# A change to a kernel

A Trainium2 kernel in raw Bass. Each change is traced through the code before it is run; then its result is given, and at the end why.

## The inputs

From the reference program:

~~~python
D_MODEL = 1024
BATCH = 1
SEQ = 512
DEPTH = 1
HEAD_DIM = 64
SB_HEADS = (D_MODEL // 2) // HEAD_DIM
DIFF_HEADS = (D_MODEL // 2) // (2 * HEAD_DIM)
SB_WIDTH = SB_HEADS * HEAD_DIM
DIFF_WIDTH = DIFF_HEADS * 2 * HEAD_DIM
MIX_WIDTH = SB_WIDTH + DIFF_WIDTH
IN_WIDTH = 3 * MIX_WIDTH
D_FF = -(-8 * D_MODEL // (3 * 256)) * 256
Q_BLOCK = 128
ROPE_THETA = 10000.0
NORM_EPS = 1e-6
SUBLN_EPS = 1e-5
N_META = 16
CHUNK = 128
PAD = CHUNK - N_META
CONF_WIDTH = D_MODEL
CONF_KERNEL = 31
SSM_INNER = 2 * D_MODEL
SSM_HEAD_DIM = 64
SSM_HEADS = SSM_INNER // SSM_HEAD_DIM
SSM_GROUPS = 4
SSM_STATE = 128
SSM_CONV = 7
XBC_WIDTH = SSM_INNER + 2 * SSM_GROUPS * SSM_STATE
N_BRANCHES = 2
N_EXPERTS = 16
CAPACITY_FACTOR = 2
EXPERT_FF = 2 * D_MODEL
OFF_CONF = 0
OFF_Z = OFF_CONF + 2 * CONF_WIDTH
OFF_XBC = OFF_Z + SSM_INNER
OFF_DT = OFF_XBC + XBC_WIDTH
OFF_GATE = OFF_DT + 2 * SSM_HEADS
IN_WIDTH_2 = OFF_GATE + N_BRANCHES * D_MODEL
EPS = 1e-6
_drawn_inputs = setup_inputs
def setup_inputs(seed=0):
    out = dict(first_inputs(seed))
    for name, value in second_inputs(seed + 1).items():
        if name != "x":
            out[name + "_2"] = value
    return out
def setup_inputs(seed=0):
    import zlib
    import numpy as np
    out = dict(_drawn_inputs(seed))
    spreads = {}
    factors = {'diff_q_norm_g': 3.395,
     'diff_k_norm_g': 3.938,
     'lambda_q1': 8.0,
     'diff_subln_g': 3.678,
     'ffn_norm_g': 3.42,
     'w_norm_mix_2': 3.529,
     'b_conf_dw_2': 4.931,
     'conf_ln_g_2': 6.998,
     'conf_ln_b_2': 7.933,
     'b_ssm_conv_2': 4.201,
     'ssm_d_2': 8.0,
     'w_ssm_norm_2': 6.086,
     'w_norm_ffn_2': 5.038,
     'w_norm_final_2': 2.958}
    for name, (base, spread) in spreads.items():
        noise = np.random.default_rng([zlib.crc32(name.encode()), seed]).standard_normal(out[name].shape)
        drawn = base * np.exp(spread * noise) if base else spread * noise
        out[name] = __import__('jax').numpy.asarray(drawn.astype(out[name].dtype))
    for name, factor in factors.items():
        out[name] = (out[name] * factor).astype(out[name].dtype)
    return out
~~~

## The kernel

This version passes the check below. Parts that the changes do not touch are left out, as marked.

~~~python
import math
from contextlib import ExitStack
import concourse.bass as bass
import numpy as np
from concourse import mybir
F32, F32R, U32 = mybir.dt.float32, mybir.dt.float32r, mybir.dt.uint32
ALU = mybir.AluOpType
ACT = mybir.ActivationFunctionType
AX_X = mybir.AxisListType.X
P = 128
D = 1024
DT = D // P
SEQ = 512
META = 16
T2 = SEQ + META
HT = T2 // 2
# ... lines 17 to 21 left out
CONF_TAPS, SSM_TAPS = 31, 7
INNER, GROUPS, STATE, HEADS = 2048, 4, 128, 32
GH = HEADS // GROUPS
# ... lines 25 to 28 left out
OFF_DT = OFF_C + GROUPS * STATE
OFF_GATE = OFF_DT + 2 * HEADS
EXPERTS, EFF = 16, 2048
EFT = EFF // P
CAP = 2 * T2 // EXPERTS
CHUNKS = [(c * P, min(P, T2 - c * P)) for c in range(-(-T2 // P))]
NC = len(CHUNKS)
# ... lines 36 to 40 left out
RING = 4
ERING = 8
# ... lines 43 to 48 stand in the diff
TOPK_ROUNDS = -(-CAP // 8)
PARAMS = {}
CONSTS = {}
def _columns(table, sizes):
    at = 0
# ... lines 54 to 57 left out
N_PARAMS = _columns(PARAMS, [
# ... lines 59 to 64 left out
def program(nc, inp, out):
    ctx = ExitStack()
    with ctx:
        def sb(name, shape):
            return ctx.enter_context(nc.sbuf_tensor(name, shape, F32))
        sems = {}
        def S(name):
            if name not in sems:
                sems[name] = ctx.enter_context(nc.semaphore(name))
            return sems[name]
        H = sb("H", [P, DT, T2])
        consts = sb("consts_sb", [P, N_CONSTS])
# ... lines 77 to 83 stand in the diff
        arena = before.enter_context(nc.sbuf_tensor("arena", [P, AR], F32))
        ring = before.enter_context(nc.sbuf_tensor("ring", [P, RING, SLOT], F32))
# ... lines 86 to 93 left out
        proj_.enter_context(nc.sbuf_tensor("below_slot_0", [P, DT * T2 + AR], F32))
# ... lines 95 to 97 left out
        ctx.enter_context(nc.sbuf_tensor("below_experts", [P, DT * T2 + E_AT], F32))
        ER = ctx.enter_context(nc.sbuf_tensor("expert_ring", [P, ERING, SLOT], F32))
# ... lines 100 to 102 left out
        def views(of, sizes):
            at, cuts = 0, []
# ... lines 105 to 117 left out
        PS = ctx.enter_context(nc.psum_tensor("PS", [P, 8, 512], F32))
        fr_dram = nc.dram_tensor("ssd_sums", [2 * HEADS, T2], F32).ap()
# ... lines 120 to 125 stand in the diff
            for shape in sizes:
                n = int(np.prod(shape))
                v = arena[:, at:at + n]
                if len(shape) == 2:
                    v = v.rearrange("p (a b) -> p a b", a=shape[0])
                if len(shape) == 3:
                    v = v.rearrange("p (a b c) -> p a b c", a=shape[0], b=shape[1])
                views.append(v)
                at += n
            assert at <= AR, at
            return views
        def C(name, n=P):
            return consts[:, CONSTS[name]:CONSTS[name] + n]
        def pcol(name, i=0):
            return par[:, PARAMS[name] + i:PARAMS[name] + i + 1]
# ... lines 141 to 146 left out
        def tok(ap, T):
            return ap if T <= 512 else ap.rearrange("p (h n) -> p h n", h=2)
        Z, SP, QK, V, MIX, ROPE = area([(3, 1280), (2, 1280), (16, SEQ), (QB, D), (DT, SEQ), (2, SEQ)])
        COS, SIN = ROPE[:, 0, :], ROPE[:, 1, :]
        scr = arena[:, 0:6400]
        PR = scr[:, 0:2048].rearrange("p (b c n) -> p b c n", b=2, c=2)
        DA = scr[:, 2048:3072].rearrange("p (b n) -> p b n", b=2)
# ... lines 154 to 163 stand in the diff
        FR = [[ring[:, 2 * b + d, 3072:4096].rearrange("p (h n) -> p h n", h=GH) for d in range(2)]
# ... lines 165 to 170 stand in the diff
        FG = arena[:, 0:D]
        FIN = ER[:, 0, :].rearrange("p (c n) -> p c n", c=4)
        AFS = small[:, 128:130]
        loads = []
        def block(kind, index, *parts):
            at, put = 0, []
            for k, n in parts:
                put.append((at, k, n))
                at += k * n
            assert at <= SLOT
            name = (kind, *index)
            loads.append((name, put, at, inp[f"w_{kind}"][FLAT[kind](*index)]))
# ... lines 183 to 186 left out
        for b in range(FFT // 2):
            block("gu", (b,), (DT, 256), (DT, 256))
        for b in range(4):
# ... lines 190 to 208 stand in the diff
        N_DENSE = len(loads)
        where = {name: n for n, (name, *_) in enumerate(loads)}
# ... lines 211 to 228 left out
        def expert_landed(eng, pair, i):
            eng.wait_ge(S(f"expert_ring{i % ERING}"), pair * 48 + 16 * (i // ERING + 1))
        def slot(name, part=0):
            at, k, n = loads[where[name]][1][part]
            return ring[:, slot_of[where[name]], at:at + k * n].rearrange("p (k n) -> p k n", k=k)
# ... lines 234 to 250 left out
        def raw(p):
            name, part, k0, n, m = pieces[p]
# ... lines 253 to 261 left out
        def freed(tag):
            b, n = order[tag]
            return S(f"freed{b}"), n
        def got(eng, tag):
            eng.wait_ge(*filled(tag))
        def free(ins, tag):
            return ins.then_inc(S(f"freed{order[tag][0]}"), 1)
        def bank(tag):
            return order[tag][0]
        def chain(eng, name):
            n = [0]
            def link(ins):
                n[0] += 1
                ins.then_inc(S(name), 1)
# ... lines 276 to 283 stand in the diff
            sq_base[nm], used_base[nm] = a, b_
            a += K
            b_ += K - 1
        NORM = {x[0]: x for x in NORMS}
# ... lines 288 to 290 left out
        def _(pe):
# ... lines 292 to 298 left out
            def fill(ins, tag):
                ins.then_inc(S(f"filled{order[tag][0]}"), 1)
            def arrived(name):
                pe.wait_ge(S(f"ring{slot_of[where[name]]}"), landed[name])
# ... lines 303 to 311 left out
            def norm_sum(nm, banks):
                _, K, T, *_ = NORM[nm]
                open_(nm, *banks)
                for k in range(K):
                    pe.wait_ge(S("sq_ready"), sq_base[nm] + k + 1)
                    for i, (lo, hi) in enumerate(halves(T)):
                        last = nc.tensor.matmul(PS[:, banks[i], 0:hi - lo], ones, SQ[:, k % 2, lo:hi],
                                                start=(k == 0), stop=(k == K - 1))
                    if k < K - 1:
                        last.then_inc(S("sq_used"), 1)
                fill(last, nm)
# ... lines 323 to 501 left out
            for b in range(4):
                for kh in range(2):
                    for mm in range(2):
                        tag = ("dn", 2 * b + mm)
                        bank = 2 * (b % 3) + mm
# ... lines 507 to 515 left out
            pe.wait_ge(S("u_ready"), u_base["n3"] + DT)
# ... lines 517 to 519 left out
            pair = [0]
            def proj(tag, w, cols, name):
                b = 2 * (pair[0] % 2)
                pair[0] += 1
                dense(tag, (b, b + 1), DT, T2, lambda k: w[:, k, cols], lambda k: U[:, k, :], reads=name)
            def xbc(g, i, j):
                name = ("xbc", g, i)
                arrived(name)
                if j < 2:
# ... lines 529 to 536 stand in the diff
                for c, (t0, n) in enumerate(CHUNKS):
                    last = nc.tensor.transpose(PS[0:n, 4 + part, c * 64:c * 64 + 64], DTF[0:64, src, t0:t0 + n],
# ... lines 539 to 553 left out
            for c, (t0, n) in enumerate(CHUNKS):
                for d, tri in enumerate((upper, lower)):
# ... lines 556 to 564 stand in the diff
                open_(("tr", g, t), 4, 5)
                for c, (t0, n) in enumerate(CHUNKS):
# ... lines 567 to 575 left out
            for g in range(GROUPS):
                tiles = [(i, j) for i in range(2) for j in range(3)]
                for t, (i, j) in enumerate(tiles):
                    if t >= 2 or (g > 0 and t == 1):
# ... lines 580 to 586 stand in the diff
                for s, c in enumerate(range(NC - 1, 0, -1)):
# ... lines 588 to 593 left out
                    arrived(name)
                    proj(("zt", 4 * g + s), slot(name), slice((s % 2) * P, (s % 2) * P + P), name)
                for c, (t0, n) in enumerate(CHUNKS):
# ... lines 597 to 604 stand in the diff
                        turn_y(g, c - 1)
# ... lines 606 to 615 left out
                    pe.wait_ge(S("m_ready"), NC * g + c + 1)
# ... lines 617 to 632 left out
            def out_dense(kind, m, src, K, per):
                name = (kind, m // per)
                arrived(name)
                w = slot(name)
                n = triple[0] % 3
# ... lines 638 to 663 stand in the diff
                out_dense("out", m, MG, DT, 4)
            norm_sum("n6", (6, 7))
            pe.wait_ge(S("u_ready"), u_base["n6"] + DT)
# ... lines 667 to 762 left out
        def _(act):
            A = nc.scalar.activation
            link = chain(act, "act_chain")
            def squares(nm, src):
                _, K, T, *_ = NORM[nm]
                for k in range(K):
                    if k >= 2:
                        act.wait_ge(S("sq_used"), used_base[nm] + k - 1)
                    A(SQ[:, k % 2, 0:T], src(k), ACT.Square).then_inc(S("sq_ready"), 1)
            def root(nm, banks, R=RS):
                _, K, T, scale, eps, _ = NORM[nm]
                got(act, nm)
                free(A(tok(R[:, 0:T], T), ps(banks, T), ACT.Sqrt, bias=pcol(eps), scale=scale), nm)
# ... lines 776 to 794 left out
            for p in range(24):
                b, m = divmod(p, 4)
                if IN_KINDS[b] != "v":
                    got(act, ("in", b, m))
                    at = {0: 0, 1: 4, 3: 8, 4: 12}[b] + m
# ... lines 800 to 830 left out
            for n in range(DIFF_HEADS * QB + 2):
                if n < DIFF_HEADS * QB:
# ... lines 833 to 838 left out
                    for c in range(2):
                        ins = A(PR[:, n % 2, c, 0:(qb + 1) * P], PS[:, b0 + c, 0:(qb + 1) * P], ACT.Exp,
# ... lines 841 to 870 left out
            def ffn_high(p):
# ... lines 872 to 875 left out
                A(split(0, p), raw(p), ACT.Copy).then_inc(S("fw_high"), 1)
            def hidden_high(m):
                act.wait_ge(*freed(("up", m)))
                A(GX[:, 0, m, :], RS[:, 0:SEQ], ACT.Copy).then_inc(S("gx_high"), 1)
# ... lines 880 to 897 left out
            for m in range(DT):
                act.wait_ge(*freed(("dn", m)))
                if m >= 2:
                    act.wait_ge(S("sq_used"), used_base["n3"] + m - 1)
# ... lines 902 to 909 left out
            A(small[0:64, 32:33], par[0:64, PARAMS["a_log"]:PARAMS["a_log"] + 1], ACT.Exp).then_inc(S("dt_parts"), 1)
            A(DTF[0:64, 2, :], DTF[0:64, 2, :], ACT.Ln, bias=par[0:64, PARAMS["one"]:PARAMS["one"] + 1]).then_inc(S("dt_parts"), 1)
            def conv_tile(g, t):
                got(act, ("xb", g, t))
                i = 6 * g + t
                if i >= 2:
# ... lines 916 to 923 stand in the diff
            act.wait_ge(*freed("FR"))
            act.dma_start(fr_dram, DTF[0:64, 3, :]).then_inc(S("fr_out"), 16)
            act.wait_ge(S("w2_arg"), 2)
            for i, (n, cs) in enumerate(((P, slice(0, 4)), (META, slice(4, 5)))):
                A(EF[0:n, cs, :], FT[0:n, cs, :], ACT.Exp).then_inc(S("ssd_exp"), 1)
# ... lines 929 to 934 stand in the diff
                if i >= 2:
# ... lines 936 to 939 left out
            def conv_silu(g, t):
# ... lines 941 to 943 left out
                co = CO[:, (6 * g + t) % 2, :]
                if t in (2, 5):
                    if g > 0:
                        got(act, ("of", g - 1, NC - 1))
                        act.wait_ge(S("m_ready"), NC * g)
                    ins = A(BF if t == 2 else CF, CO[:, (6 * g + t) % 2, :], ACT.Silu, bias=pcol("ssm_b", j))
                else:
                    ins = A(co, co, ACT.Silu, bias=pcol("ssm_b", j))
                ins.then_inc(S("conv_ready"), 1)
            def take_turned(g, t):
                tag = ("tr", g, t)
                got(act, tag)
                if g > 0:
                    got(act, ("yt", g - 1, NC - 1))
                dst = BT if t == 2 else XS[:, :, XS_AT[t] * P:XS_AT[t] * P + P]
                link(A(dst[:, 0:4, :], PS[:, 4, :].rearrange("p (c n) -> p c n", c=4), ACT.Copy))
                free(A(dst[0:META, 4, :], PS[0:META, 5, 0:P], ACT.Copy), tag)
            XS_AT = {0: 0, 1: 1, 3: 2, 4: 3}
            for g in range(GROUPS):
                for t in range(6):
                    if g > 0 or t >= 2:
                        conv_tile(g, t)
                    if t >= 1:
# ... lines 967 to 975 stand in the diff
                    tag = ("zt", 4 * g + s)
                    got(act, tag)
                    b = bank(tag)
                    free(A(tok(YT[:, 4 * g + s, :], T2), PS[:, b:b + 2, 0:HT], ACT.Silu), tag)
                for c, (t0, n) in enumerate(CHUNKS):
# ... lines 981 to 1027 stand in the diff
                    act.wait_ge(S("sq_used"), used_base["n6"] + m - 1)
                A(SQ[:, m % 2, :], H[:, m, :], ACT.Square).then_inc(S("sq_ready"), 1)
            root("n6", (6, 7))
            for c, (t0, n) in enumerate(CHUNKS):
                act.wait_ge(S("lg_max"), NC)
                ins = A(AFF[0:n, c, :], PS[0:n, 0, c * EXPERTS:(c + 1) * EXPERTS], ACT.Exp,
                        bias=small[0:n, 48 + c:49 + c], accum_out=small[0:n, 56 + c:57 + c])
                if c < NC - 1:
                    ins.then_inc(S("aff_exp"), 1)
# ... lines 1037 to 1049 left out
            def take_x(e):
                act.wait_ge(S("x_turned"), e + 1)
                A(XG[:, 0:4, :], PS[:, 1, 0:4 * CAP].rearrange("p (k n) -> p k n", k=4), ACT.Copy).then_inc(S("xg_ready"), 1)
            def expert(e, first=False, take_next=True):
                for h in range(2):
# ... lines 1055 to 1063 left out
                    A(HGM[:, h, :, :], PS[:, 3 * h, :].rearrange("p (j n) -> p j n", j=4), ACT.Copy).then_inc(S("hgm_ready"), 1)
# ... lines 1065 to 1072 left out
                A(YT1[0:LEFT, :], PS[QUAD:QUAD + LEFT, 7, :], ACT.Copy).then_inc(S("left_moved"), 1)
# ... lines 1074 to 1086 left out
        def _(dve):
            V_ = nc.vector
            link = chain(dve, "dve_chain")
            MUL, ADD, SUB = ALU.mult, ALU.add, ALU.subtract
# ... lines 1091 to 1130 left out
            def rope_norm(j):
                dve.wait_ge(*freed(("rn", j)))
                R = MIX[:, j, :]
# ... lines 1134 to 1196 left out
            for h in range(DIFF_HEADS):
                dve.wait_ge(*freed(("sl", h)))
                R = QK[:, h, :]
# ... lines 1200 to 1232 left out
            V_.scalar_tensor_tensor(DTF[0:64, 0, :], DTF[0:64, 1, :], 0.0, DTF[0:64, 2, :], ALU.max, ADD).then_inc(S("dt_done"), 1)
# ... lines 1234 to 1244 left out
            for n, cs in ((P, slice(0, 4)), (META, slice(4, 5))):
                lo, hi = cs.start * 64, cs.stop * 64
                k = cs.stop - cs.start
                ins = V_.tensor_copy(FT[0:n, cs, :], PS[0:n, 6, lo:hi].rearrange("p (c n) -> p c n", c=k))
# ... lines 1249 to 1253 left out
                ins = V_.tensor_tensor(W2[0:n, cs, :], ET[0:n, cs, :], FT[0:n, cs, :], SUB)
                ins.then_inc(S("w2_arg"), 1)
            dve.wait_ge(S("ssd_exp"), 5)
            link(V_.tensor_tensor(W2[:, 0:4, :], W2[:, 0:4, :], DTT[:, 0:4, :], MUL))
            V_.tensor_tensor(W2[0:META, 4, :], W2[0:META, 4, :], DTT[0:META, 4, :], MUL).then_inc(S("w2_ready"), 1)
# ... lines 1259 to 1262 left out
            def gate_y(g, c):
# ... lines 1264 to 1267 left out
                yv = YT[:, 4 * g:4 * g + 4, t0:t0 + n]
                free(V_.tensor_tensor(yv, yv, PS[:, 5, :].rearrange("p (j n) -> p j n", j=4)[:, :, 0:n], MUL), ("yt", g, c))
                dve.wait_ge(*freed(("yt", g, c)))
# ... lines 1271 to 1292 stand in the diff
                for t in range(6):
                    i = 6 * g + t
                    dve.wait_ge(*freed(("xb", g, t)))
                    j = 16 + (0 if t == 2 else 4) + g if t in (2, 5) else 4 * g + (t if t < 2 else t - 1)
                    if i >= 2:
                        g2, t2 = divmod(i - 2, 6)
# ... lines 1299 to 1302 left out
                    w0 = PARAMS["ssm_w"] + j * SSM_TAPS
                    co, xp = CO[:, i % 2, :], XP[:, i % 2, :]
                    for k in range(SSM_TAPS):
                        if k == 0:
                            ins = V_.tensor_scalar(co, xp[:, 0:T2], par[:, w0:w0 + 1], None, MUL)
                        else:
# ... lines 1309 to 1316 stand in the diff
                    dst = SNAP[:, c - 1, :]
                    if g > 0 and s == 0:
                        got(dve, ("ob", g - 1, 3))
                    if c == NC - 1:
                        ins = V_.tensor_copy(dst, PS[:, 6, :])
                    else:
                        link(V_.tensor_tensor(dst.rearrange("p (h w) -> p h w", h=GH),
                                              SNAP[:, c, :].rearrange("p (h w) -> p h w", h=GH),
                                              bc(ET[:, c, h8b], P, HD), MUL))
# ... lines 1326 to 1332 stand in the diff
                    got(dve, ("cb", g, c))
                    link(V_.tensor_tensor(CBM[0:n, 0, 0:n], PS[0:n, 4, 0:n], upper[0:n, 0:n], MUL))
                    free(V_.tensor_tensor(CBM[0:n, 1, 0:n], PS[0:n, 4, 0:n], lower[0:n, 0:n], MUL), ("cb", g, c))
                    dve.wait_ge(S("fr_shifted"), 2 * i + 2)
                    V_.tensor_tensor(F[0][0:n, :, 0:n], F[0][0:n, :, 0:n], F[1][0:n, :, 0:n], ALU.min).then_inc(S("min_ready"), 1)
                    if i >= 1:
# ... lines 1339 to 1348 stand in the diff
                    if c > 0:
                        got(dve, ("of", g, c))
                        link(V_.tensor_tensor(yh, PS[0:n, 6, :].rearrange("p (h w) -> p h w", h=GH),
                                              bc(EF[0:n, c, h8], n, HD), MUL))
                        free(V_.tensor_tensor(yc, yc, XD[0:n, :], ADD), ("of", g, c))
# ... lines 1354 to 1368 left out
                    if c < 4:
                        got(dve, ("sf", g, c))
                        st = ST[:, c % 2, :]
                        if c == 0:
                            ins = V_.tensor_copy(st, PS[:, 6, :])
                        else:
                            link(V_.tensor_tensor(st.rearrange("p (h w) -> p h w", h=GH),
                                                  ST[:, (c - 1) % 2, :].rearrange("p (h w) -> p h w", h=GH),
                                                  bc(ET[:, c, h8], P, HD), MUL))
# ... lines 1378 to 1393 stand in the diff
            mean = GT[:, 0, :]
            free(V_.tensor_scalar(tok(mean, T2), PS[:, 6:8, 0:HT], 1.0 / D, None, MUL), "lnm")
# ... lines 1396 to 1399 left out
            norm_apply("lnv", lambda k: CACC[:, k, :], lambda k: CACC[:, k, :], "ln_scaled")
# ... lines 1401 to 1417 stand in the diff
                b = bank(("out", m))
                free(V_.tensor_tensor(tok(H[:, m, :], T2), tok(H[:, m, :], T2), PS[:, b:b + 2, 0:HT], ADD), ("out", m))
# ... lines 1420 to 1425 left out
            dve.wait_ge(S("aff_exp"), NC - 1)
# ... lines 1427 to 1449 left out
            V_.tensor_scalar(IX2[0:E_, 64:P], IXF[0:E_, LEFT:CAP], 2.0, 1.0, MUL, ADD).then_inc(S("lists_ready"), 1)
# ... lines 1451 to 1458 left out
            dve.wait_ge(*freed(("rows", 2 * NC - 1, 1)))
# ... lines 1460 to 1504 left out
        def _(pool):
            G_ = nc.gpsimd
            MUL, SUB = ALU.mult, ALU.subtract
# ... lines 1508 to 1535 left out
            for g in range(GROUPS):
# ... lines 1537 to 1546 left out
                for c, (t0, n) in enumerate(CHUNKS):
# ... lines 1548 to 1565 left out
                    G_.tensor_tensor(F[1][0:n, :, 0:n], CBM[0:n, 1, 0:n].unsqueeze(1).to_broadcast([n, GH, n]),
                                     bc(DTT[0:n, c, h8b], n, n), MUL).then_inc(S("n1_ready"), 1)
                    pool.wait_ge(S("m_sum"), i + 1)
                    pool.wait_ge(S("e_ready"), i + 1)
                    G_.tensor_tensor(M1[0:n, :, 0:n], M1[0:n, :, 0:n], F[0][0:n, :, 0:n], MUL).then_inc(S("m_ready"), 1)
# ... lines 1571 to 1587 left out
            for b in range(TSTAGE):
                pool.wait_ge(S(f"rows_out{b}"), 16 * len(range(b, 2 * NC, TSTAGE)))
# ... lines 1590 to 1597 left out
        def _(sp):
            sp.dma_start(consts[:, :], inp["consts"]).then_inc(S("consts_in"), 16)
            sp.dma_start(par[:, :], inp["params"]).then_inc(S("consts_in"), 16)
            sp.dma_start(ROPE, inp["rope"].rearrange("p (a n) -> p a n", a=2)).then_inc(S("consts_in"), 16)
            def slot_free(n):
                tag = last_read[loads[n][0]]
                if tag[0] == "sem":
                    for sem, value in tag[1]:
                        sp.wait_ge(S(sem), value)
                else:
                    got(sp, tag)
            for n, (name, _, size, src) in enumerate(loads):
                if prev[n] is not None:
# ... lines 1611 to 1623 stand in the diff
                expert_load(0, i, i)
            def load_read(pair, i):
                r, j = divmod(i, 12)
                if j in (3, 7):
                    sp.wait_ge(S("left_summed"), pair * 16 + 8 * r + (4 if j == 3 else 8))
                elif j == 11:
                    sp.wait_ge(S("down_left_summed"), pair * 8 + 4 * r + 4)
                else:
                    sp.wait_ge(S("w_used"), pair * 72 + 36 * r + 4 * (j - j // 4) + 4)
# ... lines 1633 to 1637 left out
            sp.wait_ge(*freed("lists"))
            sp.dma_start(FG, inp["final_row"][0].partition_broadcast(P)).then_inc(S("gains_in"), 16)
# ... lines 1640 to 1642 left out
            sp.wait_ge(S("y_added"), 32 * EXPERTS)
            for c in range(4):
                sp.dma_start(FIN[:, c, :], h_rows[META + c * P:META + c * P + P, :]).then_inc(S(f"fin_in{c}"), 16)
            for c in range(4):
                sp.wait_ge(S("y_out"), c + 1)
                sp.dma_start(out[c * P:c * P + P, :], FIN[:, c, :]).then_inc(S("stored"), 16)
            sp.wait_ge(S("stored"), 64)
# ... lines 1650 to 1654 left out
def weight_slots(x):
    def cut(w, lo, hi):
        return w[:, lo:hi].reshape(-1, P, hi - lo).transpose(1, 0, 2).reshape(P, -1)
    def cuts(w, at, n):
        return [cut(w, lo, lo + n) for lo in at]
    def span(lo, count, n):
        return range(lo, lo + count * n, n)
    w1, w2 = x["w_in"][0], x["w_in_2"][0]
# ... lines 1663 to 1665 left out
    slots = {
# ... lines 1667 to 1669 left out
        "down": [cut(down[kh * 11 * P:(kh + 1) * 11 * P], b * 256, b * 256 + 256) for b in range(4) for kh in range(2)],
        "dt": cuts(w2, [OFF_DT], 64),
# ... lines 1672 to 1680 stand in the diff
    gate_up = gate_up.transpose(1, 5, 2, 4, 3, 0, 6, 7)
    down = x["w_exp_down_2"][0].reshape(EXPERTS, 4, 4, P, D).transpose(0, 1, 3, 2, 4)
# ... lines 1683 to 1703 left out
def kernel(**inputs):
# ... lines 1705 to 1708 left out
    par = np.zeros((P, N_PARAMS), np.float32)
# ... lines 1710 to 1712 left out
    tiles = lambda v: v.reshape(-1, P)
    put("attn_g", tiles(x["attn_norm_g"]))
    put("ffn_g", tiles(x["ffn_norm_g"]))
    put("mix_g", tiles(x["w_norm_mix_2"]))
    put("ffn2_g", tiles(x["w_norm_ffn_2"]))
# ... lines 1718 to 1723 left out
    put("conf_b", tiles(x["b_conf_dw_2"]))
    put("ln_g", tiles(x["conf_ln_g_2"]))
# ... lines 1726 to 1728 left out
    put("ssm_norm_g", tiles(x["w_ssm_norm_2"]))
# ... lines 1730 to 1747 left out
~~~

## The check

Each version is built for the chip and then run in the instruction-level simulator with its race detector on. The run must end, and the outputs must be finite and agree with the reference within bounds. A version can fail by a data race, a semaphore race, a deadlock, NaN or inf, wrong values, a read of memory that it has not written, or a refusal by the build. The simulator fills memory that was never written with NaN and refuses most reads of bytes that still belong to an earlier tile. The race detector takes semaphore waits and drains, with what follows from them, as order. Queue order serves between TensorE's matmuls and transposes, except in the row-tile case below; on another engine it does not order a compute instruction's write after an earlier compute instruction's read, whatever the distance. It also counts as data races, when nothing orders them, two engines on one PSUM bank and 32-partition quadrant, reads included; two matmuls from different row tiles of one tiling mode into one bank and quadrant; and two Pool instructions in which different Q7 cores both read or both write the same 16 partitions, the cores being counted from each operand's start partition. A wait on an engine's compute instruction covers its earlier compute instructions. Most reads of SBUF or PSUM bytes last written under another tensor's name are refused, padding included.

## Change 1, to the kernel above

~~~diff
--- before.py
+++ after.py
@@ -43,6 +43,20 @@
 LEFT = CAP - 64
 QUAD = 32
 TSTAGE = 3
+CONF_AHEAD = 2
+LOOP_GATES = 12
+GATES_AT = [(0, "conv"), (0, 0), (1, "conv"), (1, 0), (2, "conv"), (2, 0), (3, "conv"), (3, "late"), (3, 0), (3, 1), (3, 2), (3, 3)]
+GATE_OF = [("g1", m) for m in range(4)] + [("g2", m) for m in range(DT)]
+HALF_TAPS = (CONF_TAPS + 1) // 2
+TAP_ORDER = []
+for _u in range(DT + 1):
+    for _j in range(HALF_TAPS):
+        if _u < DT:
+            TAP_ORDER.append((_u, _j))
+        if _u > 0 and HALF_TAPS + _j < CONF_TAPS:
+            TAP_ORDER.append((_u - 1, HALF_TAPS + _j))
+TAPS_TO = [max(n for n, (u, j) in enumerate(TAP_ORDER) if u == t) + 1 for t in range(DT)]
+TAPS_BEFORE = [min(n for n, (u, j) in enumerate(TAP_ORDER) if u == t) for t in range(DT)] + [len(TAP_ORDER)]
 BIG = 1e30
 LAMBDA_INIT = 0.8 - 0.6 * math.exp(0.0)
 EPS, SUBLN_EPS = 1e-6, 1e-5
@@ -77,7 +91,7 @@
         par = sb("par", [P, N_PARAMS])
         SQ = sb("SQ", [P, 2, T2])
         RS = sb("RS", [P, T2])
-        AR = 24448
+        AR = 24816
         small = sb("small", [P, 256])
         before = ExitStack()
         U = before.enter_context(nc.sbuf_tensor("U", [P, DT, T2], F32))
@@ -120,6 +134,7 @@
         h_dram = nc.dram_tensor("residual", [P, DT, T2], F32).ap()
         x_rows = nc.dram_tensor("normed_rows", [T2, D], F32).ap()
         h_rows = nc.dram_tensor("residual_rows", [T2, D], F32).ap()
+        gate_dram = nc.dram_tensor("gate_sums", [LOOP_GATES, P, T2], F32).ap()
         h_half_rows = h_rows.rearrange("t (b n) -> (t b) n", b=2)
         def area(sizes):
             at, views = 0, []
@@ -154,10 +169,10 @@
         DAT = scr[:, 3072:4096].rearrange("p (b n) -> p b n", b=2)
         DA2 = scr[:, 4096:5120].rearrange("p (b n) -> p b n", b=2)
         ZO = [0, 512, 1024, 896]
-        (XS, BF, CF, BT, SNAP, YT, XP, CP, ST, M1, XW, YC, XD, YB, CBM, DTT, AAT, FT, EF, W2, ET) = area([
+        (XS, BF, CF, BT, SNAP, YT, XP, CP, ST, M1, XW, YC, XD, YB, CBM, DTT, AAT, FT, EF, W2, ET, GST) = area([
             (NC, 512), (T2,), (T2,), (NC, P), (4, 512), (16, T2), (2, T2 + SSM_TAPS - 1),
-            (2, T2 + CONF_TAPS - 1), (2, 512), (GH, P), (2, 512), (512,), (512,), (512,), (2, P), (NC, 64),
-            (NC, 64), (NC, 64), (NC, 64), (NC, 64), (NC, 64)])
+            (3, T2 + CONF_TAPS - 1), (2, 512), (GH, P), (2, 512), (512,), (512,), (512,), (2, P), (NC, 64),
+            (NC, 64), (NC, 64), (NC, 64), (NC, 64), (NC, 64), (T2,)])
         CACC = H
         CO = SQ
         SGB = RS
@@ -165,6 +180,7 @@
               for b in range(2)]
         MG = arena[:, 0:DT * T2].rearrange("p (a n) -> p a n", a=DT)
         GT = arena[:, 4224:4224 + 2 * T2].rearrange("p (a n) -> p a n", a=2)
+        G2 = arena[:, 14752:14752 + DT * T2].rearrange("p (a n) -> p a n", a=DT)
         DTF = arena[:, 6304:6304 + 6 * T2].rearrange("p (a n) -> p a n", a=6)
         TK, TV, IXF, IX2, AF2, AFF, AFT, TMS = area([
             (3, T2), (8 * TOPK_ROUNDS,), (8 * TOPK_ROUNDS,), (P,), (P,), (NC, EXPERTS), (EXPERTS, 2), (TSTAGE, D)])
@@ -190,19 +206,32 @@
             for kh in range(2):
                 block("down", (b, kh), (11, 256))
         block("dt", (), (DT, 64))
+        def gate_load(at):
+            for n, place in enumerate(GATES_AT):
+                if place == at:
+                    block(GATE_OF[n][0], (GATE_OF[n][1],), (DT, P))
+        def conf_load(u):
+            block("conf", (u,), (DT, P), (DT, P))
+        block("xbc", (0, 0), (DT, 256), (DT, P))
+        conf_load(0)
+        conf_load(1)
         for g in range(GROUPS):
-            for i in range(2):
-                block("xbc", (g, i), (DT, 256), (DT, P))
+            block("xbc", (g, 1), (DT, 256), (DT, P))
+            gate_load((g, "conv"))
+            gate_load((g, "late"))
             for i in range(2):
                 block("z", (g, i), (DT, 256))
-            for i in range(2):
-                block("conf", (2 * g + i,), (DT, P), (DT, P))
-        for b in range(2):
-            block("g1", (b,), (DT, 512))
+            for c in range(4):
+                gate_load((g, c))
+                if c % 2 == 0 and g < GROUPS - 1:
+                    conf_load(2 * g + CONF_AHEAD + c // 2)
+            if g < GROUPS - 1:
+                block("xbc", (g + 1, 0), (DT, 256), (DT, P))
+        for m in range(4, DT):
+            block("g1", (m,), (DT, P))
         for b in range(2):
             block("co", (b,), (DT, 512))
         for b in range(4):
-            block("g2", (b,), (DT, 256))
             block("so", (b,), (16, 256))
         for b in range(2):
             block("out", (b,), (DT, 512))
@@ -276,8 +305,8 @@
                 eng.wait_ge(S(name), n[0])
             return link
         NORMS = [("n1", DT, SEQ, 1 / D, "eps", "attn_g"), ("n2", DT, SEQ, 1 / D, "eps", "ffn_g"),
-                 ("n3", DT, T2, 1 / D, "eps", "mix_g"), ("ny", 16, T2, 1 / INNER, "eps", "ssm_norm_g"),
-                 ("lnv", DT, T2, 1 / D, "eps", "ln_g"), ("n6", DT, T2, 1 / D, "eps", "ffn2_g")]
+                 ("n3", DT, T2, 1 / D, "eps", "mix_g"), ("lnv", DT, T2, 1 / D, "eps", "ln_g"),
+                 ("ny", 16, T2, 1 / INNER, "eps", "ssm_norm_g"), ("n6", DT, T2, 1 / D, "eps", "ffn2_g")]
         sq_base, used_base = {}, {}
         a = b_ = 0
         for nm, K, *_ in NORMS:
@@ -529,8 +558,18 @@
                     proj(("xb", g, 3 * i + j), slot(name, 0), slice(j * P, j * P + P), name)
                 else:
                     proj(("xb", g, 3 * i + 2), slot(name, 1), slice(0, P), name)
+            def conf(u, part):
+                arrived(("conf", u))
+                proj((("ca", "cg")[part], u), slot(("conf", u), part), slice(0, P), ("conf", u))
+            def gates(at):
+                for n, place in enumerate(GATES_AT):
+                    if place == at:
+                        arrived(GATE_OF[n])
+                        proj(GATE_OF[n], slot(GATE_OF[n]), slice(0, P), GATE_OF[n])
             xbc(0, 0, 0)
             xbc(0, 0, 1)
+            conf(0, 0)
+            conf(0, 1)
             pe.wait_ge(S("dt_done"), 2)
             for part, src in enumerate((0, 5)):
                 open_(("dtT", part), 4 + part)
@@ -556,9 +595,8 @@
                     last = nc.tensor.matmul(PS[32 * d:32 * d + 32, 4 + c // 4, (c % 4) * P:(c % 4) * P + n],
                                             AAT[0:n, c, 32 * d:32 * d + 32], tri[0:n, 0:n], start=True, stop=True)
             fill(last, "FR")
-            def conf(u, part):
-                arrived(("conf", u))
-                proj((("ca", "cg")[part], u), slot(("conf", u), part), slice(0, P), ("conf", u))
+            conf(1, 0)
+            conf(1, 1)
             def turn(g, t):
                 src = CO[:, (6 * g + t) % 2, :] if t != 2 else BF[:, :]
                 pe.wait_ge(S("conv_ready"), 6 * g + t + 1)
@@ -580,7 +618,9 @@
                         xbc(g, i, j)
                     if t >= 2:
                         turn(g, t - 2)
+                gates((g, "conv"))
                 turn(g, 4)
+                gates((g, "late"))
                 pe.wait_ge(S("conv_ready"), 6 * g + 6)
                 pe.wait_ge(*freed(("tr", g, 2)))
                 pe.wait_ge(*freed(("tr", g, 4)))
@@ -597,8 +637,9 @@
                     if c == 0:
                         open_(("cb", g, 0), 4)
                         fill(nc.tensor.matmul(PS[0:n, 4, 0:n], BF[:, 0:n], CF[:, 0:n], start=True, stop=True), ("cb", g, 0))
-                    if c < 4:
-                        conf(2 * g + c // 2, c % 2)
+                    gates((g, c))
+                    if c < 4 and g < GROUPS - 1:
+                        conf(2 * g + CONF_AHEAD + c // 2, c % 2)
                     elif g < GROUPS - 1:
                         xbc(g + 1, 0, 0)
                     if c > 0:
@@ -638,26 +679,23 @@
                 triple[0] += 1
                 dense((kind, m), (2 * n, 2 * n + 1), K, T2, lambda k: w[:, k, (m % per) * P:(m % per) * P + P],
                       lambda k: src[:, k, :], reads=name)
-            norm_sum("ny", (6, 7))
-            for m in range(4):
-                out_dense("g1", m, U, DT, 4)
             pe.wait_ge(S("conf_tap"), DT * CONF_TAPS)
             open_("lnm", 6, 7)
             for k in range(DT):
                 for i, (lo, hi) in enumerate(halves(T2)):
                     last = nc.tensor.matmul(PS[:, 6 + i, 0:HT], ones, CACC[:, k, lo:hi], start=(k == 0), stop=(k == DT - 1))
             fill(last, "lnm")
-            for m in (4, 5):
-                out_dense("g1", m, U, DT, 4)
+            out_dense("g1", 4, U, DT, 1)
             norm_sum("lnv", (6, 7))
+            out_dense("g1", 5, U, DT, 1)
+            norm_sum("ny", (6, 7))
             for m in (6, 7):
-                out_dense("g1", m, U, DT, 4)
+                out_dense("g1", m, U, DT, 1)
             pe.wait_ge(S("conf_ready"), DT)
             for m in range(DT):
                 out_dense("co", m, CACC, DT, 4)
             pe.wait_ge(S("y_ready"), 16)
             for m in range(DT):
-                out_dense("g2", m, U, DT, 2)
                 out_dense("so", m, YT, 16, 2)
             pe.wait_ge(S("merged"), DT)
             for m in range(DT):
@@ -916,8 +954,26 @@
                     act.wait_ge(S("conv_done"), i - 1)
                 b = bank(("xb", g, t))
                 free(A(tok(XP[:, i % 2, 3:3 + T2], T2), PS[:, b:b + 2, 0:HT], ACT.Copy), ("xb", g, t))
+            def conf_gate(u):
+                got(act, ("cg", u))
+                if u >= 1:
+                    act.wait_ge(*freed(("ca", u - 1)))
+                b = bank(("cg", u))
+                free(A(tok(SGB[:, :], T2), PS[:, b:b + 2, 0:HT], ACT.Sigmoid), ("cg", u))
+            def gates_out(at):
+                for n, place in enumerate(GATES_AT):
+                    if place == at:
+                        tag = GATE_OF[n]
+                        got(act, tag)
+                        if n > 0:
+                            act.wait_ge(S("gates_out"), 16 * n)
+                        b = bank(tag)
+                        free(A(tok(GST, T2), PS[:, b:b + 2, 0:HT], ACT.Copy), tag)
+                        act.wait_ge(*freed(tag))
+                        act.dma_start(gate_dram[n], GST).then_inc(S("gates_out"), 16)
             conv_tile(0, 0)
             conv_tile(0, 1)
+            conf_gate(0)
             got(act, "FR")
             link(A(DTF[0:64, 3, 0:512], PS[0:64, 4, :], ACT.Copy))
             free(A(DTF[0:64, 3, 512:T2], PS[0:64, 5, 0:META], ACT.Copy), "FR")
@@ -929,6 +985,7 @@
                 A(W2[0:n, cs, :], W2[0:n, cs, :], ACT.Exp).then_inc(S("ssd_exp"), 1)
             A(ET[:, :, :], ET[:, :, :], ACT.Exp).then_inc(S("ssd_exp"), 1)
             act.wait_ge(S("fr_out"), 16)
+            conf_gate(1)
             def fr_load(g, c):
                 i = NC * g + c
                 t0, n = CHUNKS[c]
@@ -967,9 +1024,11 @@
                         conv_silu(g, t - 1)
                     if t >= 3:
                         take_turned(g, t - 3)
+                take_turned(g, 3)
+                gates_out((g, "conv"))
                 conv_silu(g, 5)
-                take_turned(g, 3)
                 take_turned(g, 4)
+                gates_out((g, "late"))
                 fr_load(g, 0)
                 fr_load(g, 1)
                 for s in range(4):
@@ -981,47 +1040,40 @@
                     i = NC * g + c
                     act.wait_ge(S("min_ready"), i + 1)
                     A(FR[i % 2][0][0:n, :, 0:n], FR[i % 2][0][0:n, :, 0:n], ACT.Exp).then_inc(S("e_ready"), 1)
-                    if c % 2 == 1:
-                        u = 2 * g + c // 2
-                        got(act, ("cg", u))
-                        if u >= 1:
-                            act.wait_ge(*freed(("ca", u - 1)))
-                        b = bank(("cg", u))
-                        free(A(tok(SGB[:, :], T2), PS[:, b:b + 2, 0:HT], ACT.Sigmoid), ("cg", u))
+                    gates_out((g, c))
+                    if c % 2 == 1 and g < GROUPS - 1:
+                        conf_gate(2 * g + CONF_AHEAD + c // 2)
                     if c + 2 < NC:
                         fr_load(g, c + 2)
             act.wait_ge(*freed(("yt", GROUPS - 1, NC - 1)))
-            squares("ny", lambda k: YT[:, k, :])
-            root("ny", (6, 7), GT[:, 1, :])
+            act.wait_ge(S("gates_out"), 16 * LOOP_GATES)
+            act.dma_start(MG[:, 0:4, :], gate_dram[0:4].rearrange("a p n -> p a n")).then_inc(S("g1_back"), 16)
+            act.dma_start(G2, gate_dram[4:LOOP_GATES].rearrange("a p n -> p a n")).then_inc(S("g2_back"), 16)
             def first_gate(m):
                 got(act, ("g1", m))
                 b = bank(("g1", m))
                 free(A(tok(MG[:, m, :], T2), PS[:, b:b + 2, 0:HT], ACT.Sigmoid), ("g1", m))
+            first_gate(4)
+            act.wait_ge(S("g1_back"), 16)
             for m in range(4):
-                first_gate(m)
+                A(MG[:, m, :], MG[:, m, :], ACT.Sigmoid).then_inc(S("g1_ready"), 1)
             for k in range(DT):
                 act.wait_ge(S("ln_centred"), k + 1)
                 if k >= 2:
                     act.wait_ge(S("sq_used"), used_base["lnv"] + k - 1)
                 A(SQ[:, k % 2, :], CACC[:, k, :], ACT.Square).then_inc(S("sq_ready"), 1)
             root("lnv", (6, 7))
-            for m in (4, 5):
-                first_gate(m)
+            first_gate(5)
+            squares("ny", lambda k: YT[:, k, :])
+            root("ny", (6, 7), GT[:, 1, :])
             for k in range(DT):
                 act.wait_ge(S("ln_scaled"), k + 1)
                 A(CACC[:, k, :], CACC[:, k, :], ACT.Silu, bias=pcol("ln_b", k)).then_inc(S("conf_ready"), 1)
             for m in (6, 7):
                 first_gate(m)
+            act.wait_ge(S("g2_back"), 16)
             for m in range(DT):
-                got(act, ("g2", m))
-                if m == 0:
-                    act.wait_ge(S("y_ready"), 16)
-                if m >= 2:
-                    act.wait_ge(S("merged"), m - 1)
-                else:
-                    act.wait_ge(*freed(("co", DT - 1)))
-                b = bank(("g2", m))
-                free(A(tok(GT[:, m % 2, :], T2), PS[:, b:b + 2, 0:HT], ACT.Sigmoid), ("g2", m))
+                A(G2[:, m, :], G2[:, m, :], ACT.Sigmoid).then_inc(S("g2_ready"), 1)
             for m in range(DT):
                 act.wait_ge(*freed(("out", m)))
                 if m >= 2:
@@ -1271,22 +1323,32 @@
             tap = [0]
             def conf_taps(upto):
                 while tap[0] < upto:
-                    pair, at = divmod(tap[0], 2 * CONF_TAPS)
-                    u, j = 2 * pair + at % 2, at // 2
+                    u, j = TAP_ORDER[tap[0]]
                     w0 = PARAMS["conf_w"] + u * CONF_TAPS
                     acc = CACC[:, u, :]
                     if tap[0] == 0:
                         dve.wait_ge(S("h_saved"), 16)
                     if j == 0:
                         dve.wait_ge(*freed(("ca", u)))
-                        ins = V_.tensor_scalar(acc, CP[:, u % 2, 0:T2], par[:, w0:w0 + 1], pcol("conf_b", u), MUL, ADD)
+                        ins = V_.tensor_scalar(acc, CP[:, u % 3, 0:T2], par[:, w0:w0 + 1], pcol("conf_b", u), MUL, ADD)
                     else:
-                        dve.wait_ge(S("conf_tap"), tap[0] - 1)
-                        ins = V_.scalar_tensor_tensor(acc, CP[:, u % 2, j:j + T2], par[:, w0 + j:w0 + j + 1], acc, MUL, ADD)
+                        dve.wait_ge(S("conf_tap"), TAP_ORDER.index((u, j - 1)) + 1)
+                        ins = V_.scalar_tensor_tensor(acc, CP[:, u % 3, j:j + T2], par[:, w0 + j:w0 + j + 1], acc, MUL, ADD)
                     ins.then_inc(S("conf_tap"), 1)
                     tap[0] += 1
+            def conf_in(u):
+                got(dve, ("ca", u))
+                dve.wait_ge(*freed(("cg", u)))
+                b = bank(("ca", u))
+                if u >= 3:
+                    conf_taps(TAPS_TO[u - 3])
+                    dve.wait_ge(S("conf_tap"), TAPS_TO[u - 3])
+                free(V_.tensor_tensor(tok(CP[:, u % 3, 15:15 + T2], T2), tok(SGB[:, :], T2), PS[:, b:b + 2, 0:HT], MUL),
+                     ("ca", u))
             def some_taps(n, tiles):
-                conf_taps(min(tap[0] + n, tiles * CONF_TAPS))
+                conf_taps(max(tap[0], min(tap[0] + n, TAPS_BEFORE[min(tiles, DT)])))
+            conf_in(0)
+            conf_in(1)
             for g in range(GROUPS):
                 h8 = slice(GH * g, GH * g + GH)
                 h8b = slice(32 + GH * g, 32 + GH * g + GH)
@@ -1309,8 +1371,8 @@
                             dve.wait_ge(S("conv_tap"), (SSM_TAPS - 1) * i + k)
                             ins = V_.scalar_tensor_tensor(co, xp[:, k:k + T2], par[:, w0 + k:w0 + k + 1], co, MUL, ADD)
                         ins.then_inc(S("conv_tap" if k < SSM_TAPS - 1 else "conv_done"), 1)
-                        if k < 4:
-                            some_taps(1, 2 * g)
+                        if k in (2, 5):
+                            some_taps(1, 2 * g + 2)
                 for s, c in enumerate(range(NC - 1, 0, -1)):
                     t0, n = CHUNKS[c]
                     got(dve, ("sb", g, c))
@@ -1326,7 +1388,7 @@
                         ins = V_.tensor_tensor(dst, dst, PS[:, 6, :], ADD)
                     free(ins, ("sb", g, c))
                     dve.wait_ge(*freed(("sb", g, c)))
-                    some_taps(10, 2 * g)
+                    some_taps(7, 2 * g + 2)
                 for c, (t0, n) in enumerate(CHUNKS):
                     i = NC * g + c
                     F = FR[i % 2]
@@ -1339,10 +1401,12 @@
                         got(dve, ("yd", (i - 1) // NC, (i - 1) % NC))
                     link(V_.tensor_tensor(M1[0:n, :, 0:n], CBM[0:n, 0, 0:n].unsqueeze(1).to_broadcast([n, GH, n]),
                                           bc(DTT[0:n, c, h8], n, n), MUL))
+                    some_taps(3, 2 * g + 2 + c // 2)
                     dve.wait_ge(S("n1_ready"), i + 1)
                     V_.tensor_tensor(M1[0:n, :, 0:n], M1[0:n, :, 0:n], F[1][0:n, :, 0:n], ADD).then_inc(S("m_sum"), 1)
                     if c > 0:
                         gate_y(g, c - 1)
+                    some_taps(3, 2 * g + 2 + c // 2)
                     dve.wait_ge(S("xd_ready"), i + 1)
                     yc = YC[0:n, :]
                     yh = yc.rearrange("p (h w) -> p h w", h=GH)
@@ -1378,16 +1442,8 @@
                             ins = V_.tensor_tensor(st, st, PS[:, 6, :], ADD)
                         free(ins, ("sf", g, c))
                         dve.wait_ge(*freed(("sf", g, c)))
-                    if c % 2 == 1:
-                        u = 2 * g + c // 2
-                        got(dve, ("ca", u))
-                        dve.wait_ge(*freed(("cg", u)))
-                        b = bank(("ca", u))
-                        if u >= 2:
-                            conf_taps((u // 2) * 2 * CONF_TAPS)
-                            dve.wait_ge(S("conf_tap"), (u // 2) * 2 * CONF_TAPS)
-                        free(V_.tensor_tensor(tok(CP[:, u % 2, 15:15 + T2], T2), tok(SGB[:, :], T2), PS[:, b:b + 2, 0:HT],
-                                              MUL), ("ca", u))
+                    if c % 2 == 1 and g < GROUPS - 1:
+                        conf_in(2 * g + CONF_AHEAD + c // 2)
                 gate_y(g, NC - 1)
             conf_taps(DT * CONF_TAPS)
             got(dve, "lnm")
@@ -1401,17 +1457,19 @@
             norm_apply("ny", lambda k: YT[:, k, :], lambda k: YT[:, k, :], "y_ready", GT[:, 1, :])
             for m in range(DT):
                 got(dve, ("co", m))
-                dve.wait_ge(*freed(("g1", m)))
+                if m < 4:
+                    dve.wait_ge(S("g1_ready"), m + 1)
+                else:
+                    dve.wait_ge(*freed(("g1", m)))
                 b = bank(("co", m))
                 free(V_.tensor_tensor(tok(MG[:, m, :], T2), tok(MG[:, m, :], T2), PS[:, b:b + 2, 0:HT], MUL), ("co", m))
             for m in range(DT):
                 got(dve, ("so", m))
-                dve.wait_ge(*freed(("g2", m)))
+                dve.wait_ge(S("g2_ready"), m + 1)
                 b = bank(("so", m))
-                free(V_.tensor_tensor(tok(GT[:, m % 2, :], T2), tok(GT[:, m % 2, :], T2), PS[:, b:b + 2, 0:HT], MUL),
-                     ("so", m))
+                free(V_.tensor_tensor(tok(G2[:, m, :], T2), tok(G2[:, m, :], T2), PS[:, b:b + 2, 0:HT], MUL), ("so", m))
                 dve.wait_ge(*freed(("so", m)))
-                V_.tensor_tensor(MG[:, m, :], MG[:, m, :], GT[:, m % 2, :], ADD).then_inc(S("merged"), 1)
+                V_.tensor_tensor(MG[:, m, :], MG[:, m, :], G2[:, m, :], ADD).then_inc(S("merged"), 1)
             dve.wait_ge(S("h_back"), 16)
             for m in range(DT):
                 got(dve, ("out", m))
@@ -1611,13 +1669,13 @@
                     slot_free(prev[n])
                 if name in AFTER_FFN:
                     got(sp, ("dn", DT - 1))
-                if name == ("g1", 0):
+                if name == ("co", 0):
                     sp.wait_ge(S("m_ready"), NC * GROUPS)
                 sp.dma_start(ring[:, slot_of[n], 0:size], src).then_inc(S(f"ring{slot_of[n]}"), 16)
             def expert_load(e, i, s):
                 sp.dma_start(ER[:, s, :], inp["w_experts"][bass.ds(e, 1), i].rearrange("o p n -> p (o n)"))\
                     .then_inc(S(f"expert_ring{s}"), 16)
-            got(sp, ("so", DT - 1))
+            sp.wait_ge(S("merged"), DT)
             for i in range(ERING):
                 if i >= RING:
                     slot_free(max(j for j in range(N_DENSE) if slot_of[j] == i - RING))
@@ -1672,9 +1730,9 @@
         "xbc": pairs(cuts(w2, span(OFF_X, 8, 256), 256), cuts(w2, bc, P)),
         "z": cuts(w2, span(OFF_Z, 8, 256), 256),
         "conf": pairs(cuts(w2, span(0, 8, P), P), cuts(w2, span(OFF_G, 8, P), P)),
-        "g1": cuts(w2, span(OFF_GATE, 2, 512), 512),
+        "g1": cuts(w2, span(OFF_GATE, 8, P), P),
         "co": cuts(x["w_conf_out_2"][0], span(0, 2, 512), 512),
-        "g2": cuts(w2, span(OFF_GATE + D, 4, 256), 256),
+        "g2": cuts(w2, span(OFF_GATE + D, 8, P), P),
         "so": cuts(x["w_ssm_out_2"][0], span(0, 4, 256), 256),
         "out": cuts(x["w_out_2"][0], span(0, 2, 512), 512)}
     gate_up = np.stack([x[name][0].reshape(EXPERTS, DT // 2, 2, P, 2, 2, 512) for name in ("w_exp_gate_2", "w_exp_up_2")])
~~~

### Trace

1. Hunks in the diff's order.
 - Constants: 12 loop gates, `GATES_AT`, `TAP_ORDER`, `TAPS_TO`, `TAPS_BEFORE`.
 - `AR` 24448 → 24816; new DRAM `gate_dram`.
 - `area`: `CP` gets three buffers, `GST` is added; `G2` is a view at 14752.
 - Load order: conf 0 and 1 first, gate blocks of (DT, P) in the loop, g1 4–7 after it.
 - `NORMS`: lnv before ny.
 - PE: conf 0/1 early, `gates(...)`, tail reordered, g2 gone from the tail.
 - ScalarE: `conf_gate`, `gates_out`, reload into `MG[:, 0:4]` and `G2`, `g1_ready`, `g2_ready`.
 - VectorE: taps in new order, `conf_in`, `some_taps`, products on `G2`.
 - SP: the `m_ready` wait moves to `("co", 0)`; expert loads wait for `merged`.
 - Host: g1 and g2 cut into 128-column pieces.

2. Arena sum. XS 2560, BF 3088, CF 3616, BT 4256, SNAP 6304, YT 14752, XP 15820, CP (3×558) 17494, ST 18518, M1 19542, XW 20566, YC/XD/YB 22102, CBM 22358, six tables 24278, GST 24806. This fits 24816, so the assert holds. SBUF: H 16896, SQ 4224, RS 2112, small 1024, U 16896, arena 99264 and ring 65536 make 205952 B, before `consts`, `par`, `MAXI`, `GI` and `SI`, whose sizes are left out. The Trainium skill's SBUF page gives about 208 KiB usable, leaving about 6,900 B. The exact total cannot be formed. `below_slot_0` follows `AR`; the definition of `E_AT` is left out.

3. Tap order. Row 0 has 16 entries, rows 1–7 have 31, row 8 has 15: 16+217+15 = 248 = 8×31. `TAPS_BEFORE` is 0, 16, 47, 78, 109, 140, 171, 202, 248. `TAPS_TO[0]` = 46, `[1]` = 77, `[4]` = 170. Each j>0 waits for `TAP_ORDER.index((u, j - 1)) + 1`, always an earlier entry, so the read of `acc` is ordered and no tap waits for itself.

4. Does a tap read a `CP` tile before it exists? In g=0 the limit is 47, only u=0 and 1, filled by `conf_in(0)` and `conf_in(1)` before the loop. At c=2 the limit is 78, after `conf_in(2)` at c=1; at c=4 it is 109, after `conf_in(3)`. The same holds at 2g+2+c//2 in later groups. Overwrite: `conf_in(3)` writes buffer 0 after `conf_tap` 46, which ends u=0. Closed. The pad-zeroing lines of `CP` are left out.

5. `G2` spans 14752–18976: XP, CP, ST and 458 columns of M1. Its DMA waits for `freed(("yt", GROUPS - 1, NC - 1))` and `gates_out` 192, not for `conf_tap`. Could taps still read `CP`, since `conf_taps(DT * CONF_TAPS)` follows that `gate_y`? Budget per group: conv 6×2 = 12, states 4×7 = 28, chunks 5×6 = 30.
 - g=0: 12, 40, 46, 47, then 53, 59, 65.
 - g=1: 77, 105, 109, then 115, 121, 127.
 - g=2: 139, 167, 171, then 177, 183, 189.
 - g=3: 201, 229, 235, 241, 247, and 248 in the first call of c=3.
 So the trailing `conf_taps` issues nothing, and every tap precedes `gate_y(3, 4)` on VectorE. The wait on that instruction covers its earlier ones. ST and M1 readers on PE precede `turn_y(3, 4)`, whose fill VectorE awaited; Pool's writes of M1 precede PE through `m_ready`. No race here.

6. `gates_out`. The copy into `GST` for n≥1 waits for 16·n, so the previous store has landed; `act.wait_ge(*freed(tag))` puts the copy before the DMA. One DMA is in flight at a time, so increments cannot mix. PE and ScalarE visit places in one order: g1 0 at (0,"conv"), g1 1 at (0,0), …, g2 7 at (3,3). The reload after 192 reads complete DRAM rows. `MG[:, 0:4]` is 0–2112, inside XS, whose readers precede yt(3,4).

7. Deadlock at the start. PE pairs: xb0 0, xb1 2, ca0 0, cg0 2, ca1 0, cg1 2. cg0 needs xb1 freed (`conv_tile(0, 1)`, before `conf_gate(0)`). ca1 needs ca0 freed by `conf_in(0)`, after W2 work that needs PE's dtT and the sums; those stand before `conf(1, 0)` on PE. `conf_gate(1)` needs only cg1 and ca0. No cycle.

8. Middle and last group. Chunks in g=1: zt3, gate, ca, cg, ca', cg', xb. cg needs the gate freed by `gates_out((1, 0))`, issued at c=0 after `min_ready`; ca' at PE c=2 needs `conf_in(4)` at the end of VectorE c=1, whose inputs PE gives by c=1. In g=3 gate (3,2) needs (3,0), freed at ScalarE c=0. "conv": ScalarE takes tr 3, then the gate, then silu 5; PE does turn 3, gate, turn 4, late. Consistent.

9. Ring. Consumption follows load order: xbc(0,0), conf 0, conf 1, xbc(0,1), gate, z, gate, conf, and so on. FR holds columns 3072–4095; loop blocks are at most 8·256+8·128 = 3072. The first full block is `co`, which waits `m_ready` 20; g1 4–7 hold 1024 each and load before that wait. `AFTER_FFN` is left out.

10. `SGB` is RS: `conf_gate(0)` follows cg0, which PE computed after all of `u_ready`, so n3's readers are done. For u≥1 the wait on ca u−1 guards it. Tap 0 writes H earlier than before, after `h_saved`; `conv_tap` waits cover VectorE's older reads.

11. Tail. `NORMS`, PE (lnv, g1 5, ny) and ScalarE (lnv squares, root, g1 5, ny) agree. ny's first two SQ writes follow `got(act, "lnv")`, which covers PE's last reads. g1 4–7 take pairs 0, 2, 4, 0; g1 7 needs g1 4, freed early. co needs `conf_ready` and freed pairs; ScalarE frees g1 6 and 7 after its Silu loop, for which VectorE needs only lnv. GT no longer carries second gates.

12. `G2` is multiplied after `g2_ready` m+1, and the add waits for its own product. `merged` 8 precedes expert loads, which covers the last `G2` reads that the old `("so", DT - 1)` wait would have missed. PSUM operands keep two banks by HT, legal as before.

13. No printed line yields a failure. The riskiest new access is the DMA into `G2` over `CP`; the tap count reaching 248 at g=3, c=3, before the awaited `gate_y`, closes it. Remaining doubt lies in left-out lines: `CP` pads, `E_AT`, `AFTER_FFN` and the space total. A pass is the forecast.

Verdict before the run: it passes the check (chance of passing: 80 in 100).

### Result

The version passed the check. It also gave the right result on a Trainium2 chip.

## Why change 1 passed

A near version failed with a data race:

~~~text
RaceCondition: Single-core race (core 0)
WRITE(expert_ring) without proper synchronization with prior op READ(arena) which is DVE instruction #1149, but this WRITE is only synchronized with DVE instructions through #1148. The current op is SDMA packets on HWDGE queue of SP (qSPDynamicHW) engines 0,1,2,3,4,5,6,7,8,9,10,11,12,13,14,15 (#81 on engine 0).
Prior Instruction I-12369 : DVE TensorTensor wait:S[freed2]>=64 out=[dt.float32@arena_set+2112:[[24816, 128], [1, 528]]] in=[dt.float32@arena_set+2112:[[24816, 128], [1, 528]], dt.float32@arena_set+16864:[[24816, 128], [1, 528]]] op=AluOpType.add  update:S[merged]++1
[cut]
~~~

From that version to this one:

~~~diff
--- before.py
+++ after.py
@@ -1676,5 +1676,5 @@
                 sp.dma_start(ER[:, s, :], inp["w_experts"][bass.ds(e, 1), i].rearrange("o p n -> p (o n)"))\
                     .then_inc(S(f"expert_ring{s}"), 16)
-            got(sp, ("so", DT - 1))
+            sp.wait_ge(S("merged"), DT)
             for i in range(ERING):
                 if i >= RING:
~~~

The weakest place is the handover of the arena to the expert weights. `G2` now sits at `arena[:, 14752:14752 + DT * T2]` and is read until the last `MG` + `G2` add. SP's expert loads then write `expert_ring`, which shares bytes with the arena. `sp.wait_ge(S("merged"), DT)` keeps this right: `merged` is raised by each of the eight adds, so 8 means that all of them have finished.

The near version waited for `got(sp, ("so", DT - 1))`, a fill by TensorE. The out_dense pairs rotate by three, so the fill for so 7 implies only that the product of so 4, in the same pair, was freed. The message agrees: ordered through DVE instruction #1148, with the unordered read at #1149, an add updating `merged`, with operands at arena columns 2112 and 16864. These are `MG[:, 4, :]` and `G2[:, 4, :]`, since 4 × 528 = 2112 and 14752 + 2112 = 16864. Likely the `G2` operand is the one overwritten, as `E_AT` is left out. Before the change the second operand was `GT`, columns 4224 to 5280.

The deciding rule, from the message, is that a write must be ordered after the prior read itself. A wait on the product does not cover the later add.

The trace in hindsight. Step 12 decided it: "`merged` 8 precedes expert loads, which covers the last `G2` reads that the old `("so", DT - 1)` wait would have missed", which is the near version's race. Step 13 named another place, the DMA into `G2` over `CP`, as the riskiest. Its tap count recounts to 248 at g=3, c=3, so that place also closes.

Steps 2, 4, 9 and 13 rested partly on left-out lines: the sizes of `consts` and `par`, the zeroing of `CP` pads, `E_AT` and `AFTER_FFN`. Step 5 assumed the place of `turn_y(3, 4)`. The result settles the space doubt and shows no fault from the others. The near version on a chip: not run.

To carry over. When a change moves an operand into memory that a later DMA reuses, check that the DMA is ordered after the last instruction that reads the operand. A wait on a matmul fill may cover only an earlier product.
